# A change to a kernel

A Trainium2 kernel in raw Bass. Each change is traced through the code before it is run; then its result is given, and at the end why.

## The inputs

From the reference program:

~~~python
D_MODEL = 1024
BATCH = 1
SEQ = 256
DEPTH = 1
N_ATTN_HEADS = 8
HEAD_DIM = 64
D_ATTN = N_ATTN_HEADS * HEAD_DIM
MOBA_BLOCK = 256
MOBA_TOPK = 3
Q_CHUNK = 16
N_BUCKETS = 32
MAX_EXACT = N_BUCKETS // 2
MAX_DISTANCE = 128
D_LRU = D_MODEL // 2
N_LRU_BLOCKS = 8
LRU_BLOCK = D_LRU // N_LRU_BLOCKS
LRU_CONV_W = 4
LRU_C = 8.0
D_MIX = D_ATTN + D_LRU
D_IN_PROJ = 3 * D_ATTN + 2 * D_LRU
D_FF = 2816
FFN_CONV_W = 3
RMS_EPS = 1e-6
DEPTH_2 = 2
GRID_W = 64
NA_HEADS = 16
NA_HEAD_DIM = D_MODEL // NA_HEADS
NA_WIN_H = 8
NA_WIN_W = 16
MLA_HEADS = 16
MLA_Q_LORA = D_MODEL // 4
MLA_KV_LORA = D_MODEL // 8
MLA_NOPE = 64
MLA_ROPE = 32
MLA_V = 64
ROPE_THETA = 10000.0
Q_BLOCK = 128
FFN_DIM = 2816
N_EXPERTS = 8
TOP_K = 2
EXPERT_DIM = 1792
NORM_EPS = 1e-6
_drawn_inputs = setup_inputs
def setup_inputs(seed=0):
    out = dict(first_inputs(seed))
    for name, value in second_inputs(seed + 1).items():
        if name != "x":
            out[name + "_2"] = value
    return out
def setup_inputs(seed=0):
    import zlib
    import numpy as np
    out = dict(_drawn_inputs(seed))
    spreads = {}
    factors = {'b_r': 8.0,
     'b_i': 8.0,
     'b_conv_ffn': 3.061,
     'b_ada_2': 3.505,
     'na_rpb_2': 8.0,
     'mla_q_norm_2': 8.0,
     'mla_w_uq_2': 3.033,
     'mla_kv_norm_2': 8.0,
     'final_norm_2': 5.568}
    for name, (base, spread) in spreads.items():
        noise = np.random.default_rng([zlib.crc32(name.encode()), seed]).standard_normal(out[name].shape)
        drawn = base * np.exp(spread * noise) if base else spread * noise
        out[name] = __import__('jax').numpy.asarray(drawn.astype(out[name].dtype))
    for name, factor in factors.items():
        out[name] = (out[name] * factor).astype(out[name].dtype)
    return out
~~~

## The kernel

This version passes the check below. Parts that the changes do not touch are left out, as marked.

~~~python
import math
from contextlib import ExitStack
import numpy as np
import concourse.bass as bass
from concourse import mybir
F32 = mybir.dt.float32
F32R = mybir.dt.float32r
I32 = mybir.dt.int32
ALU = mybir.AluOpType
ACT = mybir.ActivationFunctionType
AXX = mybir.AxisListType.X
P = 128
S = 256
NT = S // P
D = 1024
KT = D // P
EPS = 1e-6
HD = 64
H1 = 8
DA = H1 * HD
DL = D // 2
LT = DL // P
NBK = 32
CW = 4
FF = 2816
FT = FF // P
GU_STEPS = FT // 2
DN_CHUNKS = FT // 2
H2 = 16
GW = 64
GR = S // GW
RPB_H, RPB_W = 15, 31
# ... lines 33 to 35 left out
NE = 8
# ... lines 37 to 42 left out
CHUNK = 2048
NRAW, NSPLIT, NADA = 4, 2, 2
MOE_RAW, MOE_SPLIT = NRAW + NADA, NSPLIT + 1
NHM = 4
N_PASS = 15
W_IN = 0
W_OUT = W_IN + 10
W_UP = W_OUT + 4
W_DOWN = W_UP + 2 * GU_STEPS
W_QKV = W_DOWN + DN_CHUNKS
W_NAO = W_QKV + 12
W_GU = W_NAO + 4
W_DN2 = W_GU + 2 * GU_STEPS
W_MDN = W_DN2 + DN_CHUNKS
W_UQ = W_MDN + 2
W_UKV = W_UQ + 2
W_MLO = W_UKV + 1
# ... lines 60 to 69 stand in the diff
        [("c", 8), ("g_pre_mix", 8), ("g_pre_ffn", 8), ("w_conv_lru", 16), ("b_conv_lru", 4), ("b_r", 4),
         ("b_i", 4), ("lam", 4), ("q_norm", 2), ("kv_norm", 1), ("b_conv_ffn", 44)],
        [("b_ada", 96)],
# ... lines 73 to 75 left out
    at = 0
# ... lines 77 to 86 left out
C_ID, C_IOTA, C_TRI, C_ONE = 0, 128, 256, 384
# ... lines 88 to 94 left out
def shape_constants():
# ... lines 96 to 101 left out
    col, key = (GW - 1 - i % GW)[:, None], np.arange(GW)[None, :]
    first = np.clip(col - 8, 0, GW - 16)
# ... lines 104 to 108 left out
    for at, f in ((C_COS, np.cos), (C_SIN, np.sin)):
# ... lines 110 to 125 left out
TURN_BANK = {s: 4 if s in (1, 3) else 0 for s in STAGES}
# ... lines 127 to 130 left out
class ExpertChunk:
    def __init__(self, base, reg=None, per=0):
        assert per % MOE_RAW == 0 and per % MOE_SPLIT == 0
        self.n = base if reg is None else base + reg * per
        at, part = base % MOE_RAW, base % MOE_SPLIT
# ... lines 136 to 143 left out
class Chain:
    def __init__(self, eng, sem):
        self.eng, self.sem, self.n = eng, sem, 0
    def count(self):
        return self.n
    def mark(self, ins):
        ins.then_inc(self.sem, 1)
        self.n += 1
        return self.count()
    def after(self, mark):
        self.eng.wait_ge(self.sem, mark)
    def link(self, ins):
        self.after(self.mark(ins))
def blocks(nc, a, out):
    ctx = ExitStack()
    with ctx:
        base = [(nc.sbuf_base + 63) // 64 * 64]
        def at(name, cols, dt=F32, offset=None, parts=P):
            if offset is None:
                offset = base[0]
                base[0] += (cols * 4 + 31) // 32 * 32
                assert base[0] <= nc.sbuf_usable_end, (name, base[0], nc.sbuf_usable_end)
            t = nc.alloc_sbuf_tensor_at(name, [parts, cols], dt, offset=offset)
            return t.ap() if hasattr(t, "ap") and callable(t.ap) else t[:, :]
        def room(cols):
            o = base[0]
            base[0] += cols * 4
            assert base[0] <= nc.sbuf_usable_end, base[0]
            return o
        sems = {}
        def sem(name):
            if name not in sems:
                sems[name] = ctx.enter_context(nc.semaphore(name))
            return sems[name]
# ... lines 178 to 180 left out
        ada_at = room(NADA * CHUNK)
        ada = at("ada", NADA * CHUNK, offset=ada_at).rearrange("p (s n) -> p s n", s=NADA)
        x = at("x", NT * D).rearrange("p (t n) -> p t n", t=NT)
        xn_at = room(NT * D)
        xn = at("xn", NT * D, offset=xn_at).rearrange("p (t n) -> p t n", t=NT)
        ahi_flat, alo_flat = at("ahi", KT * S, F32R), at("alo", KT * S, F32R)
        ahi, alo = (f.rearrange("p (k s) -> p k s", k=KT) for f in (ahi_flat, alo_flat))
# ... lines 188 to 194 stand in the diff
        vecs = at("vecs", VEC_COLS)
        cst = at("cst", C_ALL)
        small = at("small", 256)
        mod = at("mod", 4 * KT)
        hm = at("hm", NHM * S).rearrange("p (r s) -> p r s", r=NHM)
        union = base[0]
        here = [union]
        def u(name, cols, dt=F32, parts=P):
            o = here[0]
            here[0] += (cols * 4 + 31) // 32 * 32
            assert here[0] <= nc.sbuf_usable_end, (name, here[0], nc.sbuf_usable_end)
# ... lines 206 to 212 stand in the diff
            sbf = u(f"scores{tag}", 2 * 512).rearrange("p (r n) -> p r n", r=2)
            pbf = u(f"probs{tag}", 3 * 512).rearrange("p (r n) -> p r n", r=3)
            ptb = u(f"probsT{tag}", 2 * 512).rearrange("p (r n) -> p r n", r=2)
            return sbf, pbf, ptb
        here[0] = union
        core1 = core_buffers("1")
        qT1 = u("qT1", LT * S).rearrange("p (k s) -> p k s", k=LT)
        kT1 = u("kT1", LT * S).rearrange("p (k s) -> p k s", k=LT)
# ... lines 221 to 233 stand in the diff
        kT2 = u("kT2", KT * S).rearrange("p (k s) -> p k s", k=KT)
        v2 = u("v2", NT * D).rearrange("p (t n) -> p t n", t=NT)
        HB = H2 // 2
        bias2 = [u("bias2a", HB * 512), at("bias2b", HB * 512, offset=ada_at)]
        bias2 = [b.rearrange("p (h t n) -> p h t n", h=HB, t=NT) for b in bias2]
        here[0] = union
# ... lines 240 to 246 left out
        here[0] = union
# ... lines 248 to 271 left out
        core = {1: core1, 2: core2, 3: core3}
        ps = ctx.enter_context(nc.psum_tensor("ps", [P, 8, 512], F32))
        ident = cst[:, C_ID:C_ID + P]
        ones = cst[:, C_ONE:C_ONE + P]
# ... lines 276 to 288 left out
        def vec(name):
            _, _, n, col = VEC[name]
            return vecs[:, col:col + n]
        scratch = nc.dram_tensor("rel_table", [H1, 512], F32).ap()
# ... lines 293 to 345 left out
        hi_done, lo_done, mm_done = sem("hi_done"), sem("lo_done"), sem("mm_done")
        moe_hi, moe_lo, moe_mm = sem("moe_hi"), sem("moe_lo"), sem("moe_mm")
        ada_used = sem("ada_used")
        def attention_plan(n):
            causal = n == 1
            seg = [(0, 0, P), (1, P, S)] if causal else [(0, 0, S), (1, S, S)]
# ... lines 352 to 356 left out
        def _(sp):
            def load(c):
# ... lines 359 to 362 left out
                sp.dma_start(view(raws[ck.slot], k, n), dram_chunk(c)).then_inc(raw_in[ck.slot], 16)
            def load_expert(c, src, reg=None, per=0):
                ck = ExpertChunk(c, reg, per)
                if ck.first_use and ck.slot >= NRAW:
                    sp.wait_ge(sem("roped"), 1)
                elif ck.first_use:
                    sp.wait_ge(lo_done, 2 * (W_MOE + c - NRAW + 1))
                else:
                    sp.wait_ge(moe_lo, ck.n + 1)
                    if reg is not None:
                        sp.sem_inc(sem("sync_step"), 1)
                k, n = expert_shape(c)
                sp.dma_start(view(raws[ck.slot], k, n), src).then_inc(moe_in[ck.slot], 16)
            def load_ada(layer, j):
                g = layer * ADA_CHUNKS + j
                sp.wait_ge(ada_used, g + 1)
                part, k = j // KT, j % KT
# ... lines 380 to 397 stand in the diff
                return gu + c
            sp.dma_start(x, a["x"][0].rearrange("(t p) n -> p t n", p=P)).then_inc(sem("x_in"), 16)
            sp.dma_start(cst, a["consts"]).then_inc(sem("cst_in"), 16)
# ... lines 401 to 406 stand in the diff
                    rp = a["na_rpb_2"]
                    first = (hb * HB * RPB_H + i + 7 - r) * RPB_W + 15 - (GW - 1)
                    src = bass.AP(rp.tensor, rp.offset + first, [[1, GW], [RPB_H * RPB_W, HB], [1, GW]])
                    dst = bias2[hb][GW * (r % 2):GW * (r % 2) + GW, :, r // 2, i * GW:(i + 1) * GW]
                    sp.dma_start(dst, src).then_inc(sem(f"bias2_in{hb}"), 16)
            for c in range(at_, W_GU):
                load(c)
# ... lines 414 to 420 stand in the diff
            for c in range(at_, W_MOE):
                load(c)
            gu = a["moe_w_gu_2"][0].rearrange("e (k p) n -> p e k n", p=P)
            dn = a["moe_w_down_2"][0].rearrange("e (k p) n -> p e k n", p=P)
            def expert_chunk(c, e):
                if c < 16:
                    j, part, half = c // 4, c % 4 // 2, c % 2
# ... lines 428 to 433 left out
            sp.wait_ge(sem("experts_known"), 1)
            sp.wait_ge(lo_done, 2 * W_MOE)
            sp.wait_ge(sem("roped"), 1)
# ... lines 437 to 452 left out
        def _(pe):
# ... lines 454 to 497 left out
            def output_projection(first, k_all, bhi, blo, s, gated=None, after=None):
                def outs(t):
                    return [(n * 512, 512, ps[:, 4 + 2 * t + n, :]) for n in range(2)]
                for c in range(k_all // 2 - 1):
                    if gated:
                        pe.wait_ge(gated, c + 1)
                    for q in range(2):
                        begin(first + c, q)
                        k = 2 * c + q
                        for t in range(NT):
                            m = rows_block(first + c, q, 2, D, k, k == 0, False, bhi, blo, t, outs(t))
                        done(m)
                    if after:
                        after(c)
                c = k_all // 2 - 1
                if gated:
                    pe.wait_ge(gated, c + 1)
                begin(first + c, 1)
                for t in range(NT):
                    for q in range(2):
                        m = rows_block(first + c, q, 2, D, 2 * c + q, False, q == 1, bhi, blo, t, outs(t))
                    if t == 0:
                        m.then_inc(sem("tile_done"), 1)
                m.then_inc(mm_done, 2)
                if after:
                    after(c)
            def gate_up(gu, stage):
                for j in range(GU_STEPS):
                    pe.wait_ge(sem(f"gu_free{stage}"), j + 1)
# ... lines 527 to 563 stand in the diff
                        if i >= 2:
                            pe.wait_ge(sem("a_exp" if before else "a_sfree"), HEADS0[n] + i - 1)
                        if before:
# ... lines 567 to 617 left out
            def lru_gates(c):
                if c == 2:
                    pe.wait_ge(sem("rel_read"), 1)
                if c == 4:
                    pe.wait_ge(sem("wri_in"), 1)
                    pe.wait_ge(sem("xc_ready"), LT)
# ... lines 624 to 631 left out
            def head(ap):
                return lambda h: ap[HD * (h % 2):HD * (h % 2) + HD, h // 2, :]
# ... lines 634 to 660 stand in the diff
            rows_form(W_UKV, 1, 2048, ahi[:, 2:3], alo[:, 2:3], lambda t: [(n * 512, 512, ps[:, 4 * t + n, :]) for n in range(4)])
            pe.wait_ge(sem("ktok_ready"), 1)
# ... lines 663 to 787 left out
        def _(act):
            def split(c):
                ck = Chunk(c)
                act.wait_ge(raw_in[ck.slot], 16 * ck.loads)
                same = c < NSPLIT or chunk_shape(c) == chunk_shape(c - NSPLIT)
                for q in range(2):
                    if c >= NSPLIT:
                        act.wait_ge(mm_done, 2 * (c - NSPLIT) + (q + 1 if same else 2))
                    act.activation(part_of(whi[ck.half], c, q), part_of(raws[ck.slot], c, q), ACT.Copy).then_inc(hi_done, 1)
# ... lines 797 to 891 left out
            def attention(n, scale, side=None):
                heads, causal, seg = attention_plan(n)
                biased = n != 3
                for i in range(-1 if side else 0, heads + 5):
                    if side and 0 <= i + 1 < heads:
                        side(i + 1)
                    if 0 <= i < heads:
                        act.wait_ge(sem("a_max"), HEADS0[n] + i + 1)
                        if i >= 3:
                            act.wait_ge(sem("a_turned"), HEADS0[n] + i - 2)
                        for s, (qt, col, w) in enumerate(seg):
                            src = core[n][0][:, i % 2, col:col + w] if biased else ps[:, i % 2, col:col + w]
                            m = act.activation(core[n][1][:, i % 3, col:col + w], src, ACT.Exp,
                                               scale=1.0 if biased else scale,
                                               bias=(mx if biased else nmx)[:, i, qt:qt + 1],
                                               accum_out=sume[:, i, qt:qt + 1])
                        m.then_inc(sem("a_exp"), 1)
                    h = i - 2
                    if 0 <= h < heads:
                        act.wait_ge(sem("a_turned"), HEADS0[n] + h + 1)
                        if h >= 2:
                            act.wait_ge(sem("a_pv"), HEADS0[n] + h - 1)
                        w = 384 if causal else 512
                        o, src = core[n][2][:, h % 2, 0:w], ps[:, 2 + h % 2, 0:w]
                        if biased:
                            run = P if causal else GW
                            o, src = o.rearrange("p (b n) -> p b n", n=run), reversed_in(src, run)
                        act.activation(o, src, ACT.Copy)\
                            .then_inc(sem("a_pT"), 1)
                    h = i - 4
                    if 0 <= h < heads and h % 2 == 1:
                        j = h // 2
                        act.wait_ge(sem("a_pv"), HEADS0[n] + h + 1)
                        act.activation(ahi[:, j], ps[:, 4 + j % 2, 0:S], ACT.Copy).then_inc(sem("a_ohi"), 1)
# ... lines 926 to 928 left out
            def gate_biases(layer):
                for g in range(2):
                    src = a["b_ada_2"][layer:layer + 1, (2 + 3 * g) * D:(3 + 3 * g) * D].broadcast_to([P, D])
                    act.dma_start(gate_row[layer][g], src).then_inc(sem("gbias_in"), 16)
            def down(first, chunks):
                for c in range(chunks - 1):
                    split(first + c + 2)
            for k in range(LT):
                act.wait_ge(sem("lru_v"), k + 1)
                act.activation(lru[4][:, k], lru[4][:, k], ACT.Sqrt).then_inc(sem("lru_sqrt"), 1)
            attention(1, 1.0)
            for k in range(LT):
                act.wait_ge(sem("lru_out"), k + 1)
                act.activation(ahi[:, LT + k], lru[0][:, k], ACT.Copy).then_inc(sem("lru_hi"), 1)
# ... lines 943 to 946 left out
            act.dma_start(gvec, a["g_post_ffn"][0:1, :].broadcast_to([P, D])).then_inc(sem("gvec_in"), 16)
            turned(1)
            gate_biases(0)
            def ffn_conv(j, s):
                taps, b = vec("w_conv_ffn2"), vec("b_conv_ffn")
                for h in range(2):
                    for f in range(2):
# ... lines 954 to 974 stand in the diff
            split(W_QKV + 1)
            turned(2)
            for c in range(12):
                split(W_QKV + c + 2)
                act.wait_ge(mm_done, 2 * (W_QKV + c + 1))
# ... lines 980 to 988 left out
                act.activation(o, i, ACT.Copy).then_inc(sem("qkv2_free"), 1)
            attention(2, 1.0)
            down(W_NAO, 4)
            norm(3)
# ... lines 993 to 999 stand in the diff
            turned(4)
            split(W_UQ)
            split(W_UQ + 1)
            act.wait_ge(mm_done, 2 * W_UQ)
            act.wait_ge(sem("aT_ready"), TURN0[4] + KT)
            act.wait_ge(sem("mla_down"), 1)
# ... lines 1006 to 1010 left out
            act.activation(stm[:, 0:2], ssm[:, 0:2], ACT.Sqrt, scale=1.0 / QL, bias=epsc).then_inc(sem("stdm"), 1)
            act.activation(stm[:, 2:4], ssm[:, 2:4], ACT.Sqrt, scale=1.0 / KVL, bias=epsc).then_inc(sem("stdm"), 1)
# ... lines 1013 to 1090 left out
        def _(ve):
            own = Chain(ve, sem("ve_own"))
            def split(c):
                ck = Chunk(c)
                for q in range(2):
                    ve.wait_ge(hi_done, 2 * c + q + 1)
                    ve.tensor_tensor(part_of(wlo[ck.half], c, q), part_of(raws[ck.slot], c, q),
                                     part_of(whi[ck.half], c, q).bitcast(F32), ALU.subtract).then_inc(lo_done, 1)
# ... lines 1099 to 1110 left out
            def turned(s, scale, shift=None, tiles=KT, between=None):
                for k in range(tiles):
# ... lines 1113 to 1115 left out
                    src = ps[:, TURN_BANK[s] + k // 2, k % 2 * S:(k % 2 + 1) * S]
# ... lines 1117 to 1120 left out
                    m.then_inc(sem("modulated"), 1)
                    if between is not None and k == 3:
                        between()
# ... lines 1124 to 1130 stand in the diff
                    m = ve.tensor_scalar(o, ada[:, g % NADA], ck, None, ALU.mult)
                else:
                    ve.wait_ge(ada_used, g + NADA)
                    m = ve.scalar_tensor_tensor(o, ada[:, g % NADA], ck, o, ALU.mult, ALU.add)
                m.then_inc(ada_used, 1)
            ve.memset(epsc, EPS).then_inc(sem("eps_set"), 1)
            ve.sem_inc(ada_used, NADA)
            ve.sem_inc(moe_lo, MOE_RAW)
            ve.sem_inc(sem("pr_ready1"), 1)
            ve.sem_inc(sem("pr_ready3"), 1)
            ve.sem_inc(sem("gu_free1"), 2)
            ve.sem_inc(sem("gu_free3"), 2)
            z1 = own.mark(ve.memset(wr, 0.0))
            own.after(z1)
            ve.memset(wi, 0.0).then_inc(sem("wri_zero"), 1)
# ... lines 1146 to 1175 left out
            for c in range(10):
                split(c + 2)
                if c < 2:
                    for f in range(2):
                        k = 2 * c + f
                        ve.wait_ge(sem("tap3"), 2 * c + 2)
                        src = ps[:, 4 + c, f * S:(f + 1) * S]
# ... lines 1183 to 1187 left out
                                own.link(m)
                        m.then_inc(sem("xc_ready"), 1)
                    ve.wait_ge(sem("xc_ready"), 2 * c + 2)
# ... lines 1191 to 1196 stand in the diff
                ve.wait_ge(sem("exp_a"), k + 1)
# ... lines 1198 to 1208 stand in the diff
                        sc = ps[:, i % 2, 0:w_all]
                        if bias:
                            if i >= 2:
                                ve.wait_ge(sem("a_exp"), HEADS0[n] + i - 1)
                            src = core[n][0][:, i % 2, 0:w_all]
                            if n == 2:
                                ve.wait_ge(sem("bias2_masked"), 1 + i // HB)
# ... lines 1216 to 1218 left out
                        else:
                            src = sc
# ... lines 1221 to 1234 left out
                    if 0 <= h < heads and h % 2 == 1:
                        j = h // 2
                        ve.wait_ge(sem("a_ohi"), HEADS0[n] // 2 + j + 1)
                        ve.tensor_tensor(alo[:, j], ps[:, 4 + j % 2, 0:S], ahi[:, j].bitcast(F32), ALU.subtract)\
                            .then_inc(sem("a_out"), 1)
# ... lines 1240 to 1245 stand in the diff
                ve.tensor_tensor(lru[0][:, k], lru[5][:, k], lru[1][:, k], ALU.mult).then_inc(sem("lru_out"), 1)
            ve.wait_ge(sem("bias1_in"), 32)
            attention(1, HD ** -0.5, lambda i: bias1[:, i, :], lru_late)
            for k in range(LT):
                ve.wait_ge(sem("lru_hi"), k + 1)
                own.mark(ve.tensor_tensor(alo[:, LT + k], lru[0][:, k], ahi[:, LT + k].bitcast(F32), ALU.subtract))
# ... lines 1252 to 1259 stand in the diff
                    ve.wait_ge(sem("std"), NT * RMS0[f"r{s}"] + t + 1)
                    own.link(ve.reciprocal(rstd[:, t:t + 1], std[:, t:t + 1]))
                    o = ps[:, 4 + 2 * t:6 + 2 * t, :].rearrange("p b n -> p (b n)")
                    own.link(ve.scalar_tensor_tensor(xn[:, t], o, rstd[:, t:t + 1], gvec, ALU.mult, ALU.mult))
                    ve.tensor_tensor(x[:, t], x[:, t], xn[:, t], ALU.add).then_inc(sem("x_ready"), 1)
            def residual_gate(s, first):
                gate = gate_row[(s - 2) // 2][(s - 2) % 2]
                for t in range(NT):
                    if t == 0:
                        ve.wait_ge(sem("tile_done"), s + 1)
                    else:
                        ve.wait_ge(mm_done, 2 * first)
# ... lines 1272 to 1364 stand in the diff
            split(W_UQ + 1)
            ve.wait_ge(mm_done, 2 * W_UQ)
# ... lines 1367 to 1370 left out
            m.then_inc(sem("mla_down"), 1)
            ve.wait_ge(sem("mla_down"), 1)
# ... lines 1373 to 1376 left out
            for t in range(NT):
                own.mark(ve.tensor_scalar(xn[:, t, 0:QL], xn[:, t, 0:QL], rsm[:, t:t + 1], None, ALU.mult))
                ve.tensor_scalar(xn[:, t, QL:QL + KVL], xn[:, t, QL:QL + KVL], rsm[:, 2 + t:3 + t], None, ALU.mult)\
# ... lines 1380 to 1385 stand in the diff
            shape = [P, NT, NH3, 16]
            qr = qtok[:, :, :, HD:QKW].rearrange("p t h (i two) -> p t h i two", two=2)
            trig = [cst[:, at_:at_ + 32].rearrange("p (t o i) -> p t o i", t=NT, o=1).broadcast_to(shape)
# ... lines 1389 to 1397 left out
            ve.sem_inc(sem("roped"), 1)
# ... lines 1399 to 1564 left out
        def _(po):
            def turned(s, tiles=KT):
                for k in range(tiles):
                    po.wait_ge(sem("aT_hi"), TURN0[s] + k + 1)
                    po.tensor_tensor(alo[:, k], hm[:, k % NHM], ahi[:, k].bitcast(F32), ALU.subtract)\
                        .then_inc(sem("aT_ready"), 1)
            def attention(n):
                heads, causal, seg = attention_plan(n)
                for h in range(heads):
                    po.wait_ge(sem("a_rsum"), HEADS0[n] + h + 1)
                    for qt, col, w in seg:
# ... lines 1576 to 1603 stand in the diff
                mask = cst[:, C_NAM:C_NAM + GW].rearrange("p (o j) -> p o j", o=1).broadcast_to([P, HB * NT * GR, GW])
                v = bias2[hb].rearrange("p h t (i j) -> p (h t i) j", j=GW)
# ... lines 1606 to 1612 stand in the diff
            po.wait_ge(sem("mix_ready3"), 1)
            po.dma_start(rtr.rearrange("p (k e) -> p k e", k=KT), a["moe_w_router_2"][0].rearrange("(k p) e -> p k e", p=P))\
                .then_inc(sem("router_dma"), 16)
            po.dma_start(final_scale, a["final_norm_2"].rearrange("(o n) -> o n", o=1).broadcast_to([P, D])).then_inc(sem("final_in"), 16)
            po.wait_ge(sem("router_dma"), 16)
            po.sem_inc(sem("router_in"), 1)
            turned(5)
            def gathered_lo(count):
                po.wait_ge(sem("hc_hi"), count)
                po.tensor_tensor(hclo, hc, hchi.bitcast(F32), ALU.subtract).then_inc(sem("hc_ready"), 1)
            po.wait_ge(sem("experts_known"), 1)
# ... lines 1624 to 1660 left out
~~~

## The check

Each version is built for the chip and then run in the instruction-level simulator with its race detector on. The run must end, and the outputs must be finite and agree with the reference within bounds. A version can fail by a data race, a semaphore race, a deadlock, NaN or inf, wrong values, a read of memory that it has not written, or a refusal by the build. The simulator fills memory that was never written with NaN and refuses most reads of bytes that still belong to an earlier tile.

## Change 1, to the kernel above

~~~diff
--- before.py
+++ after.py
@@ -60,10 +60,10 @@
 W_MOE = W_MLO + 4
 ADA_CHUNKS = 24
 ADA_COLS = 2 * D
-ADA_MIX = 4
-ADA_EARLY = ADA_MIX + 1
-ADA_LATE = ADA_EARLY + GU_STEPS - 1
-SUM_AFTER = [2, 5, 9]
+ADA_FIRST = KT
+ADA_MIX = [[8, 9, 10], [0, 1, 2]]
+ADA_UP = [{2: 11, 5: 12, 8: 13}, {j: 3 + j for j in range(GU_STEPS)}]
+ADA_DOWN = 14
 VEC = {}
 def _plan_vectors():
     tiles = [
@@ -188,7 +188,8 @@
         raws = [raw[:, s] for s in range(NRAW)] + [ada[:, s] for s in range(NADA)]
         whi = [whi2[:, s] for s in range(NSPLIT)] + [ahi_flat]
         wlo = [wlo2[:, s] for s in range(NSPLIT)] + [alo_flat]
-        gates = at("gates", 2 * D).rearrange("p (g n) -> p g n", g=2)
+        gates_at = room(2 * D)
+        gates = at("gates", 2 * D, offset=gates_at).rearrange("p (g n) -> p g n", g=2)
         gvec = at("gvec", D)
         gate_row = [[gates[:, 0], gates[:, 1]], [gates[:, 0], gvec]]
         final_scale = gates[:, 1]
@@ -206,7 +207,7 @@
             return at(name, cols, dt, offset=o, parts=parts)
         ghi = u("ghi", FT * S, F32R).rearrange("p (k s) -> p k s", k=FT)
         glo = u("glo", FT * S, F32R).rearrange("p (k s) -> p k s", k=FT)
-        acc = u("acc", 6 * D)
+        acc_first1 = u("acc_first1", ADA_COLS)
         cv = at("cv", 2 * 2 * 2 * S, offset=xn_at)[:, 0:4 * S].rearrange("p (h f s) -> p h f s", h=2, f=2)
         pr = at("pr", 4 * S, offset=xn_at + 4 * S * 4)[:, 0:2 * S].rearrange("p (f s) -> p f s", f=2)
         def core_buffers(tag):
@@ -221,13 +222,16 @@
         v1 = u("v1", NT * DA).rearrange("p (t n) -> p t n", t=NT)
         bias1 = u("bias1", H1 * 384).rearrange("p (h n) -> p h n", h=H1)
         lru = [u(f"lru{n}", LT * S).rearrange("p (k s) -> p k s", k=LT) for n in range(6)]
+        acc_mid = at("acc_mid", ADA_COLS, offset=here[0] - ADA_COLS * 4)
+        acc_ends = u("acc_ends", ADA_COLS)
+        acc = [[acc_ends, acc_mid, acc_ends], [acc_first1, acc_mid, acc_ends]]
         here[0] = union
         rows = u("rows", 4 * P).rearrange("p (n c) -> p n c", n=4)
         here[0] = base[0]
-        wr = at("wr", LT * P, offset=ada_at).rearrange("p (k c) -> p k c", k=LT)
-        wi = at("wi", LT * P, offset=ada_at + LT * P * 4).rearrange("p (k c) -> p k c", k=LT)
-        tbl = at("tbl", 512, offset=ada_at + 2 * LT * P * 4, parts=8)
-        relb = at("relb", H1, offset=ada_at + 2 * LT * P * 4 + 2048, parts=NBK)
+        wr = at("wr", LT * P, offset=gates_at).rearrange("p (k c) -> p k c", k=LT)
+        wi = at("wi", LT * P, offset=gates_at + LT * P * 4).rearrange("p (k c) -> p k c", k=LT)
+        tbl = at("tbl", 512, offset=gates_at + 2 * LT * P * 4, parts=8)
+        relb = at("relb", H1, offset=gates_at + 2 * LT * P * 4 + 2048, parts=NBK)
         here[0] = union
         core2 = core_buffers("2")
         qT2 = u("qT2", KT * S).rearrange("p (k s) -> p k s", k=KT)
@@ -380,18 +384,19 @@
                 src = a["w_ada_2"][layer][k * P:(k + 1) * P, part * ADA_COLS:(part + 1) * ADA_COLS]
                 sp.dma_start(ada[:, g % NADA], src).then_inc(ada_in[g % NADA], 16)
             def load_ffn(gu, layer):
-                sp.wait_ge(sem(f"ada_free{layer}"), 1)
-                load_ada(layer, 0)
+                if layer:
+                    sp.wait_ge(sem("ada_free1"), 1)
                 for c in range(NRAW):
-                    load_ada(layer, 1 + c)
+                    if c < len(ADA_MIX[layer]):
+                        load_ada(layer, ADA_MIX[layer][c])
                     load(gu + c)
                 for j in range(GU_STEPS):
                     load(gu + NRAW + 2 * j)
                     load(gu + NRAW + 2 * j + 1)
-                    if ADA_EARLY + j < ADA_LATE:
-                        load_ada(layer, ADA_EARLY + j)
+                    if j in ADA_UP[layer]:
+                        load_ada(layer, ADA_UP[layer][j])
                 c = 2 * GU_STEPS + NRAW
-                for j in range(ADA_LATE, ADA_CHUNKS):
+                for j in range(ADA_DOWN, ADA_CHUNKS):
                     load(gu + c)
                     load_ada(layer, j)
                     c += 1
@@ -401,6 +406,8 @@
             sp.wait_ge(sem("rows_in"), 16 * ROW_DMAS)
             for c in range(W_UP):
                 load(c)
+                if NRAW <= c < NRAW + ADA_FIRST:
+                    load_ada(0, c - NRAW)
             at_ = load_ffn(W_UP, 0)
             def load_bias2(hb, r):
                 for i in range(GR):
@@ -414,7 +421,7 @@
                 n = c - (W_QKV + NRAW)
                 if n == 0:
                     sp.wait_ge(mm_done, 2 * W_QKV)
-                    sp.wait_ge(sem("gate_sum0"), 2)
+                    sp.wait_ge(ada_used, NADA + ADA_CHUNKS)
                 if 0 <= n < 2 * GR:
                     load_bias2(n // GR, n % GR)
             at_ = load_ffn(W_GU, 1)
@@ -527,37 +534,26 @@
                     for part in range(2):
                         columns_form(gu + 2 * j + part, [ps[:, 2 * (j % 2) + part, f * S:(f + 1) * S] for f in range(2)], ahi, alo,
                                      TURN0[stage] if j == part == 0 else None)
-            def modulation(layer):
-                def columns(n0, part):
-                    for n in range(KT):
-                        m = pe.matmul(ps[:, 0, n0 + n:n0 + n + 1], acc[:, (part * KT + n) * P:(part * KT + n + 1) * P],
-                                      ones[:, 0:1], start=True, stop=True)
-                    m.then_inc(sem(f"mod_turned{layer}"), 1)
-                def gate(g, n, bank):
-                    col = (2 + 3 * g) * D + n * 512
-                    pe.matmul(ps[:, bank, :], ones, acc[:, col:col + 512], start=True, stop=True).then_inc(sem(f"gate_sum{layer}"), 1)
-                def after(c):
-                    if c not in SUM_AFTER:
-                        return
-                    part = SUM_AFTER.index(c)
-                    pe.wait_ge(ada_used, NADA + ADA_CHUNKS * layer + KT * (part + 1))
-                    if part == 0:
-                        pe.wait_ge(sem(f"gu_free{1 + 2 * layer}"), GU_STEPS + 2)
-                        columns(0, 0)
-                        columns(KT, 1)
-                    elif part == 1:
-                        gate(0, 0, 1)
-                        gate(0, 1, 2)
-                        columns(2 * KT, 3)
-                    else:
-                        columns(3 * KT, 4)
-                        gate(1, 0, 3)
-                        pe.wait_ge(sem(f"gate_read{layer}"), 1)
-                        gate(1, 1, 1)
-                return after
-            def attention(n, q_ap, k_ap, v_ap, before=None):
+            def sum_columns(layer, seg, bank):
+                pe.wait_ge(ada_used, NADA + ADA_CHUNKS * layer + KT * (seg + 1))
+                for n in range(2 * KT):
+                    src, at_ = acc[layer][seg], n * P
+                    if seg:
+                        part = 3 + n // KT
+                        src, at_ = acc[layer][part // 2], part % 2 * D + n % KT * P
+                    m = pe.matmul(ps[:, bank, n:n + 1], src[:, at_:at_ + P], ones[:, 0:1], start=True, stop=True)
+                m.then_inc(sem(f"mod_sum{layer}"), 1)
+            def sum_gate(layer, g, bank):
+                part = 2 + 3 * g
+                for n in range(2):
+                    col = part % 2 * D + n * 512
+                    m = pe.matmul(ps[:, bank + n, :], ones, acc[layer][part // 2][:, col:col + 512], start=True, stop=True)
+                m.then_inc(sem(f"gate_sum{layer}"), 1)
+            def attention(n, q_ap, k_ap, v_ap, before=None, also=None):
                 heads, causal, seg = attention_plan(n)
                 for i in range(-1 if before else 0, heads + 3):
+                    if also:
+                        also(i)
                     if before and i + 1 < heads:
                         before(i + 1)
                     if 0 <= i < heads:
@@ -634,27 +630,47 @@
             attention(1, head(qT1), head(kT1), lambda h, kt: v1[:, kt, HD * h:HD * h + HD])
             pe.wait_ge(sem("mix_ready"), 1)
             output_projection(W_OUT, KT, ahi, alo, 0)
+            sum_columns(0, 0, 3)
             transposes(1)
+            pe.wait_ge(sem("mod_read0"), 1)
             gate_up(W_UP, 1)
-            output_projection(W_DOWN, FT, ghi, glo, 1, sem("gT_ready1"), modulation(0))
-            pe.wait_ge(sem("gate_read0"), 2)
+            output_projection(W_DOWN, FT, ghi, glo, 1, sem("gT_ready1"))
+            pe.wait_ge(sem("gu_free1"), GU_STEPS + 2)
+            sum_columns(0, 2, 0)
+            pe.wait_ge(sem("mod_read0"), 2)
             transposes(2)
             projection(W_QKV, 12, 8, "qkv2", 2)
             pe.wait_ge(sem("qkv2_free"), 12)
-            attention(2, head(qT2), head(kT2), lambda h, kt: v2[:, kt, HD * h:HD * h + HD])
+            def gates2(i):
+                if i == 1:
+                    sum_gate(0, 0, 6)
+                elif i == 9:
+                    pe.wait_ge(sem("gate_read0"), 1)
+                    sum_gate(0, 1, 6)
+            attention(2, head(qT2), head(kT2), lambda h, kt: v2[:, kt, HD * h:HD * h + HD], None, gates2)
             pe.wait_ge(sem("mix_ready2"), 1)
             output_projection(W_NAO, KT, ahi, alo, 2)
             transposes(3)
             gate_up(W_GU, 3)
-            output_projection(W_DN2, FT, ghi, glo, 3, sem("gT_ready3"), modulation(1))
-            pe.wait_ge(sem("gate_read1"), 2)
+            def shifts4(c):
+                if c == 1:
+                    pe.wait_ge(sem("gu_free3"), GU_STEPS + 2)
+                    sum_columns(1, 0, 0)
+            output_projection(W_DN2, FT, ghi, glo, 3, sem("gT_ready3"), shifts4)
+            sum_columns(1, 2, 1)
+            pe.wait_ge(sem("mod_read1"), 2)
             transposes(4)
             for c in range(2):
                 n = MLA_DN // 2
                 rows_form(W_MDN + c, KT, n, ahi, alo, lambda t: [(0, n, ps[:, 4 + t + 2 * c, 0:n])], TURN0[4] if c == 0 else None)
+            pe.wait_ge(sem("mla_down"), 1)
+            sum_gate(1, 0, 4)
+            sum_gate(1, 1, 6)
             transposes("m", 3)
             pe.wait_ge(sem("aT_ready"), TURN0["m"] + 3)
             for c in range(2):
+                if c == 1:
+                    pe.wait_ge(sem("gate_read1"), 2)
                 rows_form(W_UQ + c, 2, 768, ahi, alo,
                           lambda t: [(n * 384, 384, ps[:, 4 * c + 2 * t + n, 0:384]) for n in range(2)])
             pe.wait_ge(sem("uq_read"), 2)
@@ -954,21 +970,34 @@
                         k = (1 - h) * FT + f + 2 * j
                         m = act.activation(cv[:, h, f], ps[:, 2 * s + h, f * S:(f + 1) * S], ACT.Identity,
                                            scale=taps[:, k:k + 1], bias=b[:, k:k + 1])
-                m.then_inc(sem("tap2"), 1)
-                act.wait_ge(sem("conv_done"), j + 1)
-                act.activation(cv[:, 0], cv[:, 0], ACT.Gelu_apprx_tanh).then_inc(sem("gelu_done"), 1)
-            def gate_up(gu, stage):
+                        m.then_inc(sem("tap2"), 1)
+            def gated_hi(j, stage):
+                act.wait_ge(sem(f"pr_ready{stage}"), j + 2)
+                act.activation(ghi[:, 2 * j:2 * j + 2, :], pr, ACT.Copy).then_inc(sem(f"pr_hi{stage}"), 1)
+            def gate_up_conv(gu):
                 for j in range(GU_STEPS):
                     split(gu + 2 * j + 2)
+                    if j:
+                        act.wait_ge(sem("conv_done"), j)
+                        act.activation(cv[:, 0], cv[:, 0], ACT.Gelu_apprx_tanh).then_inc(sem("gelu_done"), 1)
+                        gated_hi(j - 1, 1)
                     split(gu + 2 * j + 3)
                     act.wait_ge(mm_done, 2 * (gu + 2 * j + 2))
-                    act.wait_ge(sem(f"pr_ready{stage}"), j + 1)
-                    if stage == 1:
-                        ffn_conv(j, j % 2)
-                    else:
-                        act.activation(cv[:, 0].rearrange("p f s -> p (f s)"), ps[:, 2 * (j % 2), :], ACT.Silu)\
-                            .then_inc(sem("silu_done"), 1)
-            gate_up(W_UP, 1)
+                    ffn_conv(j, j % 2)
+                act.wait_ge(sem("conv_done"), GU_STEPS)
+                act.activation(cv[:, 0], cv[:, 0], ACT.Gelu_apprx_tanh).then_inc(sem("gelu_done"), 1)
+                gated_hi(GU_STEPS - 1, 1)
+            def gate_up_silu(gu):
+                for j in range(GU_STEPS):
+                    split(gu + 2 * j + 2)
+                    if j:
+                        gated_hi(j - 1, 3)
+                    act.wait_ge(mm_done, 2 * (gu + 2 * j + 1))
+                    act.activation(cv[:, 0].rearrange("p f s -> p (f s)"), ps[:, 2 * (j % 2), :], ACT.Silu)\
+                        .then_inc(sem("silu_done"), 1)
+                    split(gu + 2 * j + 3)
+                gated_hi(GU_STEPS - 1, 3)
+            gate_up_conv(W_UP)
             down(W_DOWN, DN_CHUNKS)
             residual_rms(1, W_QKV)
             norm(2)
@@ -993,7 +1022,7 @@
             split(W_GU + 1)
             turned(3)
             gate_biases(1)
-            gate_up(W_GU, 3)
+            gate_up_silu(W_GU)
             down(W_DN2, DN_CHUNKS)
             norm(4)
             split(W_MDN + 1)
@@ -1124,7 +1153,7 @@
             def modulate_part(layer, j):
                 g = layer * ADA_CHUNKS + j
                 part, k = j // KT, j % KT
-                o = acc[:, part * ADA_COLS:(part + 1) * ADA_COLS]
+                o = acc[layer][part]
                 ck = vec("c")[:, k:k + 1]
                 ve.wait_ge(ada_in[g % NADA], 16 * (g // NADA + 1))
                 if k == 0:
@@ -1191,6 +1220,8 @@
                     ve.sem_inc(sem("in_free"), 1)
                 if c == 4:
                     decay()
+                if c >= 2:
+                    modulate_part(0, c - 2)
             ve.wait_ge(sem("in_free"), 10)
             ve.sem_inc(sem("qkv_ready"), 1)
             for k in range(LT):
@@ -1198,11 +1229,11 @@
                 own.link(ve.tensor_tensor(lru[5][:, k], lru[2][:, k], lru[2][:, k], ALU.mult))
                 own.link(ve.scalar_tensor_tensor(lru[4][:, k], lru[5][:, k], 1.0, lru[4][:, k], ALU.add, ALU.mult))
                 ve.tensor_scalar(lru[4][:, k], lru[4][:, k], -1.0, 0.0, ALU.mult, ALU.max).then_inc(sem("lru_v"), 1)
-            for k in range(LT):
-                own.link(ve.tensor_tensor(lru[3][:, k], lru[3][:, k], lru[0][:, k], ALU.mult))
-            def attention(n, scale, bias=None, late=None):
+            def attention(n, scale, bias=None, late=None, also=None):
                 heads, causal, seg = attention_plan(n)
                 for i in range(heads + 5):
+                    if also:
+                        also(i)
                     if i < heads:
                         ve.wait_ge(sem("a_score"), HEADS0[n] + i + 1)
                         w_all = 384 if causal else 512
@@ -1240,6 +1271,7 @@
                     if late and 0 <= i - 1 < LT:
                         late(i - 1)
             def lru_late(k):
+                own.link(ve.tensor_tensor(lru[3][:, k], lru[3][:, k], lru[0][:, k], ALU.mult))
                 ve.wait_ge(sem("lru_sqrt"), k + 1)
                 own.link(ve.tensor_tensor(lru[3][:, k], lru[3][:, k], lru[4][:, k], ALU.mult))
                 own.link(ve.tensor_tensor_scan(lru[5][:, k], lru[2][:, k], lru[3][:, k], 0.0, ALU.mult, ALU.add))
@@ -1252,8 +1284,6 @@
             own.after(own.count())
             ve.wait_ge(sem("a_out"), HEADS0[2] // 2)
             ve.sem_inc(sem("mix_ready"), 1)
-            ve.wait_ge(sem("mix_ready"), 1)
-            ve.sem_inc(sem("ada_free0"), 1)
             def residual_norm(s, loads):
                 ve.wait_ge(sem("gvec_in"), 16 * loads)
                 for t in range(NT):
@@ -1272,93 +1302,115 @@
                     o = ps[:, 4 + 2 * t:6 + 2 * t, :].rearrange("p b n -> p (b n)")
                     own.link(ve.tensor_tensor(xn[:, t], o, gate, ALU.mult))
                     ve.tensor_tensor(x[:, t], x[:, t], xn[:, t], ALU.add).then_inc(sem("x_ready"), 1)
-            def down(first, chunks, layer=None, j=0, end=ADA_CHUNKS, also=None):
+            def down(first, chunks, layer=None, pieces=(), also=None):
                 for c in range(chunks):
                     if also:
                         also(c)
                     if c < chunks - 1:
                         split(first + c + 2)
-                    if layer is not None and j + c < end:
-                        modulate_part(layer, j + c)
-            down(W_OUT, 4, 0, 0, ADA_MIX)
+                    if c < len(pieces):
+                        modulate_part(layer, pieces[c])
+            def shifts(layer, n):
+                ve.wait_ge(sem(f"mod_sum{layer}"), n + 1)
+                b = vec("b_ada")[:, layer * 6 * KT:(layer + 1) * 6 * KT]
+                bank = (0 if n else 3) if layer == 0 else n
+                for two in range(2):
+                    part = 3 * n + two
+                    m = own.mark(ve.scalar_tensor_tensor(
+                        mod[:, (2 * n + two) * KT:(2 * n + two + 1) * KT], ps[:, bank, two * KT:(two + 1) * KT],
+                        float(two), b[:, part * KT:(part + 1) * KT], ALU.add, ALU.add))
+                own.after(m)
+                ve.sem_inc(sem(f"mod_read{layer}"), 1)
+            def gate_rows(layer, g, bank):
+                ve.wait_ge(sem("gbias_in"), 32 * (layer + 1))
+                ve.wait_ge(sem(f"gate_sum{layer}"), g + 1)
+                o = gate_row[layer][g]
+                ve.tensor_tensor(o, o, ps[:, bank:bank + 2, :].rearrange("p b n -> p (b n)"), ALU.add)\
+                    .then_inc(sem(f"gate_read{layer}"), 1)
+            down(W_OUT, 4, 0, ADA_MIX[0])
             residual_norm(0, 1)
             norm(1)
+            shifts(0, 0)
             turned(1, vec("g_pre_ffn"), between=lambda: split(W_UP + 1))
-            for j in range(ADA_MIX, ADA_EARLY):
-                modulate_part(0, j)
             def taps(j):
-                ve.wait_ge(sem("tap2"), j + 1)
                 w01 = vec("w_conv_ffn01")
                 for d in (1, 2):
                     for h in range(2):
                         for f in range(2):
                             k = (2 - d) * 2 * FT + (1 - h) * FT + f + 2 * j
+                            if d == 1:
+                                ve.wait_ge(sem("tap2"), 4 * j + 2 * h + 2)
                             m = own.mark(ve.scalar_tensor_tensor(
                                 cv[:, h, f, d:S], ps[:, 2 * (j % 2) + h, f * S:f * S + S - d], w01[:, k:k + 1],
                                 cv[:, h, f, d:S], ALU.mult, ALU.add))
                     own.after(m)
                 ve.sem_inc(sem("conv_done"), 1)
                 ve.sem_inc(sem("gu_free1"), 1)
-            def gated(j):
-                ve.wait_ge(sem("silu_done"), j + 1)
-                up = ps[:, 2 * (j % 2) + 1, :].rearrange("p (f s) -> p f s", f=2)
-                ve.wait_ge(sem("pr_free3"), j + 1)
-                own.link(ve.tensor_tensor(pr, cv[:, 0], up, ALU.mult))
-                ve.sem_inc(sem("pr_ready3"), 1)
-                ve.sem_inc(sem("gu_free3"), 1)
-            def gate_up(gu, stage, layer):
+            def product(j, stage):
+                if stage == 1:
+                    ve.wait_ge(sem("gelu_done"), j + 1)
+                    other = cv[:, 1]
+                else:
+                    ve.wait_ge(sem("silu_done"), j + 1)
+                    ve.wait_ge(mm_done, 2 * (W_GU + 2 * j + 2))
+                    other = ps[:, 2 * (j % 2) + 1, :].rearrange("p (f s) -> p f s", f=2)
+                if j:
+                    ve.wait_ge(sem(f"gT_ready{stage}"), j)
+                ve.tensor_tensor(pr, cv[:, 0], other, ALU.mult).then_inc(sem(f"pr_ready{stage}"), 1)
+                if stage == 3:
+                    ve.wait_ge(sem("pr_ready3"), j + 2)
+                    ve.sem_inc(sem("gu_free3"), 1)
+            def gated_lo(j, stage):
+                ve.wait_ge(sem(f"pr_hi{stage}"), j + 1)
+                ve.tensor_tensor(glo[:, 2 * j:2 * j + 2, :], pr, ghi[:, 2 * j:2 * j + 2, :].bitcast(F32), ALU.subtract)\
+                    .then_inc(sem(f"gT_ready{stage}"), 1)
+            def gate_up_conv(gu):
                 for j in range(GU_STEPS):
                     split(gu + 2 * j + 2)
+                    if j:
+                        product(j - 1, 1)
+                    if j in ADA_UP[0]:
+                        modulate_part(0, ADA_UP[0][j])
+                    if j:
+                        gated_lo(j - 1, 1)
                     split(gu + 2 * j + 3)
-                    if stage == 1:
-                        taps(j)
-                    if ADA_EARLY + j < ADA_LATE:
-                        modulate_part(layer, ADA_EARLY + j)
-                    if stage == 3:
-                        gated(j)
-            def modulation(layer):
-                ve.wait_ge(sem(f"mod_turned{layer}"), 4)
-                b = vec("b_ada")[:, layer * 6 * KT:(layer + 1) * 6 * KT]
-                for n, part in enumerate((0, 1, 3, 4)):
-                    m = own.mark(ve.scalar_tensor_tensor(mod[:, n * KT:(n + 1) * KT], ps[:, 0, n * KT:(n + 1) * KT],
-                                                         1.0 if n % 2 else 0.0, b[:, part * KT:(part + 1) * KT], ALU.add, ALU.add))
-                own.after(m)
-            def gate_rows(layer, g):
-                ve.wait_ge(sem("gbias_in"), 32 * (layer + 1))
-                for n in range(2):
-                    ve.wait_ge(sem(f"gate_sum{layer}"), 2 * g + n + 1)
-                    o = gate_row[layer][g][:, n * 512:(n + 1) * 512]
-                    m = ve.tensor_tensor(o, o, ps[:, 1 + (2 * g + n) % 3, :], ALU.add)
-                m.then_inc(sem(f"gate_read{layer}"), 1)
-            def modulate(layer):
-                def also(c):
-                    if c == SUM_AFTER[1] + 2:
-                        gate_rows(layer, 0)
-                    elif c == DN_CHUNKS - 1:
-                        modulation(layer)
-                        gate_rows(layer, 1)
-                return also
-            gate_up(W_UP, 1, 0)
-            down(W_DOWN, DN_CHUNKS, 0, ADA_LATE, also=modulate(0))
+                    taps(j)
+                product(GU_STEPS - 1, 1)
+                gated_lo(GU_STEPS - 1, 1)
+            def gate_up_silu(gu):
+                for j in range(GU_STEPS):
+                    split(gu + 2 * j + 2)
+                    if j:
+                        gated_lo(j - 1, 3)
+                    if j in ADA_UP[1]:
+                        modulate_part(1, ADA_UP[1][j])
+                    split(gu + 2 * j + 3)
+                    product(j, 3)
+                gated_lo(GU_STEPS - 1, 3)
+            gate_up_conv(W_UP)
+            down(W_DOWN, DN_CHUNKS, 0, range(ADA_DOWN, ADA_CHUNKS))
             residual_norm(1, 2)
+            shifts(0, 1)
             norm(2)
             turned(2, mod[:, KT:2 * KT], mod[:, 0:KT], between=lambda: split(W_QKV + 1))
             for c in range(12):
                 split(W_QKV + c + 2)
-            attention(2, HD ** -0.5, lambda i: bias2[i // HB][:, i % HB].rearrange("p t n -> p (t n)"))
+            def gates2(i):
+                if i in (3, 11):
+                    gate_rows(0, i // 8, 6)
+            attention(2, HD ** -0.5, lambda i: bias2[i // HB][:, i % HB].rearrange("p t n -> p (t n)"), also=gates2)
             ve.wait_ge(sem("a_out"), HEADS0[3] // 2)
             ve.sem_inc(sem("mix_ready2"), 1)
             ve.wait_ge(sem("mix_ready2"), 1)
             ve.sem_inc(sem("ada_free1"), 1)
-            down(W_NAO, 4, 1, 0, ADA_MIX)
+            down(W_NAO, 4, 1, ADA_MIX[1])
             residual_gate(2, W_GU)
             norm(3)
             turned(3, mod[:, 3 * KT:4 * KT], mod[:, 2 * KT:3 * KT], between=lambda: split(W_GU + 1))
-            for j in range(ADA_MIX, ADA_EARLY):
-                modulate_part(1, j)
-            gate_up(W_GU, 3, 1)
-            down(W_DN2, DN_CHUNKS, 1, ADA_LATE, also=modulate(1))
+            gate_up_silu(W_GU)
+            down(W_DN2, DN_CHUNKS, 1, range(ADA_DOWN, ADA_CHUNKS), lambda c: shifts(1, 0) if c == 3 else None)
             residual_gate(3, W_MDN)
+            shifts(1, 1)
             norm(4)
             turned(4, mod[:, KT:2 * KT], mod[:, 0:KT], between=lambda: split(W_MDN + 1))
             split(W_UQ)
@@ -1380,6 +1432,8 @@
                     .then_inc(sem("xn_ready"), 1)
             own.after(own.count())
             turned("m", vecs[:, VEC["q_norm"][3]:VEC["q_norm"][3] + 3], None, 3)
+            gate_rows(1, 0, 4)
+            gate_rows(1, 1, 6)
             split(W_UKV)
             split(W_MLO)
             ve.wait_ge(sem("uq_read"), 2)
@@ -1576,28 +1630,10 @@
                         v = core[n][1][:, h % 3, col:col + w]
                         m = po.tensor_scalar(v, v, rsum[:, h, qt:qt + 1], 1.0, ALU.mult, ALU.mult)
                     m.then_inc(sem("a_norm"), 1)
-            def gate_up(stage):
-                for j in range(GU_STEPS):
-                    if stage == 1:
-                        po.wait_ge(sem("gelu_done"), j + 1)
-                        if j:
-                            po.wait_ge(sem("gT_ready1"), j)
-                        po.tensor_tensor(pr, cv[:, 0], cv[:, 1], ALU.mult).then_inc(sem("pr_ready1"), 1)
-                    po.wait_ge(sem(f"pr_ready{stage}"), j + 2)
-                    o = ghi[:, 2 * j:2 * j + 2, :]
-                    po.tensor_copy(o, pr).then_inc(sem(f"pr_hi{stage}"), 1)
-                    po.wait_ge(sem(f"pr_hi{stage}"), j + 1)
-                    po.tensor_tensor(glo[:, 2 * j:2 * j + 2, :], pr, o.bitcast(F32), ALU.subtract)\
-                        .then_inc(sem(f"gT_ready{stage}"), 1)
-                    if stage == 3:
-                        po.wait_ge(sem("gT_ready3"), j + 1)
-                        po.sem_inc(sem("pr_free3"), 1)
             po.wait_ge(sem("eps_set"), 1)
-            po.sem_inc(sem("pr_free3"), 1)
             turned(0)
             attention(1)
             turned(1)
-            gate_up(1)
             turned(2)
             for hb in range(2):
                 po.wait_ge(sem(f"bias2_in{hb}"), 16 * GR * GR)
@@ -1606,7 +1642,6 @@
                 po.tensor_tensor(v, v, mask, ALU.add).then_inc(sem("bias2_masked"), 1)
             attention(2)
             turned(3)
-            gate_up(3)
             turned(4)
             turned("m", 3)
             attention(3)
~~~

### Trace

1. The hunks in order.
 - Constants: SUM_AFTER goes; ADA_MIX and ADA_UP become chunk lists, and ADA_DOWN is the first chunk of down.
 - `gates` gets `gates_at`. `wr`, `wi`, `tbl`, `relb` move from `ada_at` to `gates_at`.
 - `acc` (6*D in the union) splits into `acc_first1`, `acc_mid`, `acc_ends`.
 - SP: layer 0's first 8 ada chunks load during W_IN; the bias2 gate becomes `ada_used >= NADA + 24`.
 - PE: `modulation` becomes `sum_columns`/`sum_gate`, on banks 3, 0, 1, 4-7.
 - ACT: the ghi copy moves from Pool; `tap2` counts per activation.
 - DVE: product, gated_lo, shifts, gate_rows, `lru_late`.
 - Pool: gate_up goes.

2. Ada chunk schedule. Layer 0: 0..7 in W_IN, 8, 9, 10 in the mix, 11, 12, 13 in up, 14..23 in down. Layer 1: 0, 1, 2, then 3..13 over j=0..10 (GU_STEPS = 22//2 = 11), then 14..23. Both lists cover 0..23 in order. DVE uses the same lists: `c >= 2` gives c-2 = 0..7 over c=2..9, `down(W_OUT, 4, 0, ADA_MIX[0])` takes three, ADA_UP at j = 2, 5, 8, then range(14,24) over 11 trips. The counts match.

3. Can SP block in W_IN? `load_ada(0, c-4)` at c=4..11 waits `ada_used >= g+1`. Start value is NADA=2, so g=0 and 1 pass and g=2 needs 3, after modulate 0. `ada_used` is bumped once per modulate. SP order: load(4), ada0, load(5), ada1, load(6), ada2 (needs modulate 0 at DVE c=2). DVE at c=2 first splits chunk 4, loaded already. g=7 needs ada_used 8, that is modulate 5 at c=7, whose split(9) was loaded before ada5. Load c=11 follows ada6, which needs modulate 4 (c=6, split 8). No cycle. In `load_ffn` up: j=2 loads chunks to gu+9, then ada 11, needing ada_used 12, modulate 9, which is in the W_OUT phase. Fine. In down, ada j precedes gu+c+1; DVE splits first+c+2 then modulates 14+c, and SP is four raw chunks ahead. Load of 16 needs modulate 14 at c=0. Closed.

4. Space and overlap of the modulation accumulators. `acc[0]` is [ends, mid, ends], so parts 0 and 2 share `acc_ends`. Part 2's first write, k==0, is g=16, in `down` of W_DOWN at c=2, after `sum_columns(0,0,3)`; its reader finished because `shifts(0,0)` waited `mod_sum0`. Good. k==0 waits `ada_in` and overwrites with no accumulate.
 `acc_mid` sits at here[0]-ADA_COLS*4 after lru5: 2*D = 2048 columns, and each lru is LT*S = 1024, so it covers lru4 and lru5. Part 1 begins at j=8, in down(W_OUT) c=0, after attention 1. lru readers: lru4 last read by DVE in lru_late, and by ACT sqrt before. lru5 is last read by DVE. DVE's own reads: `lru_out` tensor_tensor increments `lru_out`, and then DVE waited `lru_hi`, which ACT gives after `lru_out`. Ordered.
 `acc_ends` sits beyond lru, written from W_IN on. Does it fit? The union already held the 22*256*2+6144 = 17408-column layout; the new one is core1 (3584) + qT1, kT1, v1 (1024 each) + bias1 3072 + lru 6144 + 2048 = 17920 columns. The core2 section (3584 + 2048*3 + 4096 = 13824) is smaller.

5. Question: does `acc_ends` overlap ghi/glo? They take 11264 columns from union; acc_first1 runs to 13312. acc_mid spans 13824 to 15872 (3584+3072+3072+6144 = 15872), and acc_ends 15872 to 17920. No overlap. Among the printed sections the old top was 17408, and the new top is 512 columns (2048 bytes) higher; the limit cannot be formed, since core3 and the expert buffers are left out. bias2 at core2: 3584+2048+2048+2048+4096 = 13824, exactly acc_mid's start, so bias2a loading during acc's use in gate sums does not collide. That alignment explains why `sum_gate(0,...)` may run inside attention 2: it reads part 2 (acc_mid) and part 5 (acc_ends).

6. bias2b lies at `ada_at`, 8*512 = 4096 columns, exactly NADA*CHUNK. It waits `ada_used >= 26`, that is all 24 uses of layer 0. For bias2a in the union below 13824: it overlaps ghi/glo (gated by mm_done 2*W_QKV) and acc_first1 (layer 1 only). acc_first1, columns 11264 to 13312, overlaps bias2a (9728 to 13824); layer 1 part 0 starts after ada_free1. Closed.

7. `wr`, `wi`, `tbl`, `relb` over gates. gates is 2048 columns: wr 512, wi 512, tbl 512, relb 8, ending at 1544. First later writer: gate_biases(0) after turned(1), via ACT queue. lru_gates reads of wr/wi on PE finished before output projection. tbl's DRAM write and relb's matmul precede bias1. Ordered through mix_ready and onward. The wri DMA needs memset, unchanged.

8. PE `sum_columns(0,0,3)`: waits ada_used >= 2+8. Bank 3 is a transposed-probs bank of attention 1 (`ps[:, 2 + h % 2]`); ACT's reads precede mix_ready. TURN_BANK for stage 1 is 4, so transposes use 4-7. Output projection uses 4..7. gate_up at j=1 writes banks 2 and 3; PE waits mod_read0 >= 1. Good.
 `sum_columns(0,2,0)`: seg=2 needs ada_used 2+24. part 3 -> acc[1] offset D; part 4 -> acc[2] offset 0. Correct. Bank 0: gu_free1 >= 13 means DVE finished all. TURN_BANK for 2 is 0, so transposes(2) waits mod_read0 >= 2. Good.

9. sum_gate(0,0,6) at i==1 inside attention 2. PV output banks are 4 + j%2, so 4 and 5; scores 0,1; turned 2,3. Banks 6,7 were used by qkv2 projection; PE waited qkv2_free 12. DVE gate_rows at i=3 waits gate_sum0 1; PE i=1 needs scores only. At i=11 gate_rows waits gate_sum0 2 issued at PE i=9 after gate_read0. PE i=9 needs DVE i=3. Closed. gate_row[0][0] is gates[:,0], read in residual_gate(2) later on DVE: gate_rows increments gate_read0, and DVE's read follows through many waits (mix_ready2, a_out), without a direct wait on the write for g=1. PE waits gate_read0 1 only; for g=1 the next use is residual_gate(3), far off. Is that completion observed?

10. For gate g=1 of layer 0, value 2 of `gate_read0` is never waited. The read is gate_row[(3-2)//2][1] = gate_row[0][1], DVE in residual_gate(3), and gate_biases(1) on ACT rewrites gates[:,0] and gvec only. DVE's own chain: `own.link` after later instructions waits for completion of those; in-order completion on one engine then covers an earlier write. The Trainium skill states VectorE queues are strict FIFO, and a later waited instruction covers it. Layer 1: PE waits gate_read1 >= 2.

11. Gate_biases(1) writes gates[:,0] after turned(3), following residual_gate(2) reads. gvec was read in residual_norm(1). Closed. final_scale shares gates[:,1], loaded by Pool after mix_ready3, left as before.

12. gate_up_conv: ACT j: split, gelu(j-1) after conv_done j, gated_hi(j-1) waits pr_ready1 >= j+1 (seed 1, product j-1 gives j+1). Then ffn_conv(j) overwrites cv[:,0] and cv[:,1]; product j-1 read both, complete by pr_ready. ACT used to wait pr_ready1 j+1; now gated_hi covers it. PSUM: ACT reads banks 2s..; DVE taps d=2 runs without waiting? 
 Taps: `tap2` now counts 4 per j. d=1, h=0 waits 4j+2 and h=1 waits 4j+4, so each wait covers both f of that h. DVE reads bank 2s while ACT reads 2s+1, and `own.after(m)` closes d=1 before d=2 reuses cv.

13. Product: `gT_ready1 >= j` means glo j-1 has read pr, and pr_hi, awaited by gated_lo, covers ACT's read. Last trip j=10: ACT gelu after conv_done 11, product gives pr_ready1 12, gated_hi(10) waits 12. For silu, ACT waits mm_done for the first chunk only and reads bank 2*(j%2); PE writes the next bank. Product waits both, then frees with gu_free3: 2+11 = 13, matching `GU_STEPS + 2`. cv[:,0] is rewritten at j only after gated_hi(j-1). DVE and ACT issue orders interleave with no cycle.

14. Layer 1 tail: bank 0 at c=1 after gu_free3 13, bank 1 after the projection; transposes(4), banks 0-3, wait mod_read1 2. mod[0:2KT] is rewritten at c=3, after turned(2) consumed it. `sum_gate(1)` uses banks 4-7 after mla_down; W_UQ c=1 waits gate_read1 2. ACT's reads after mla_down (left out) may touch xn or PSUM; the printed lines do not show it. Likewise, whether core3 has early writes over acc_mid before sum_gate is not shown; the printed qtok work follows uq_read, and DVE reaches it after gate_rows.

15. `vec("c")` is now read at c=2 of W_IN, far earlier. Its writer is left out, but w_conv_lru from the same row tile is needed by c<2 as well. `lru_late` now multiplies lru3 by lru0 before the write of lru0, each linked.

16. Forecast: no fault follows from the printed lines. The riskiest access is sum_gate(1) reading acc_mid/acc_ends late and writing banks 4-7, closed by `pe.wait_ge(sem("mla_down"), 1)` and the `gate_read1` wait. Unseen MLA buffers and the early `c` leave some doubt.

Verdict before the run: it passes the check (chance of passing: 74 in 100).

### Result

The version passed the check. It also gave the right result on a Trainium2 chip.

## Why change 1 passed

A near version failed with a data race:

~~~text
PsumBankConflict: PSUM bank conflict (core 0): DVE READ(ps) and the earlier Activation READ(ps) both use PSUM bank 0, partitions 0-31, and nothing orders them: the earlier instruction is Activation instruction #159 and engine DVE is only synchronized with Activation instructions through #158.
Prior Instruction I-6832 : ACT Activation out=[dt.float32@cv_67_set+256:[[2048, 128], [1, 256]]] in=[dt.float32@ps_set+256:[[4096, 128], [1, 256]], dt.float32@vecs_59_set+82:[[331, 128], [1, 1]], dt.float32@vecs_59_set+310:[[331, 128], [1, 1]], 0] func=ActivationFunctionType.Identity  update:S[tap2]++1
[cut]
~~~

From that version to this one:

~~~diff
--- before.py
+++ after.py
@@ -1340,5 +1340,5 @@
                             k = (2 - d) * 2 * FT + (1 - h) * FT + f + 2 * j
                             if d == 1:
-                                ve.wait_ge(sem("tap2"), 4 * j + 2 * h + f + 1)
+                                ve.wait_ge(sem("tap2"), 4 * j + 2 * h + 2)
                             m = own.mark(ve.scalar_tensor_tensor(
                                 cv[:, h, f, d:S], ps[:, 2 * (j % 2) + h, f * S:f * S + S - d], w01[:, k:k + 1],
~~~

The easiest place to break is the tap hand-over in `gate_up_conv`. ACT now puts `.then_inc(sem("tap2"), 1)` on each of its four activations per step, so DVE may start while ACT is still reading. For one `h`, both activations (f=0 and f=1) read halves of one bank, `ps[:, 2 * s + h, ...]`.

DVE's `ve.wait_ge(sem("tap2"), 4 * j + 2 * h + 2)` releases only after both: at j=0, value 2 for bank 0 and value 4 for bank 1. DVE can then work on bank 0 while ACT reads bank 1. The d=2 pass needs no `tap2` wait, since it follows all of d=1.

The near version waited for `4 * j + 2 * h + f + 1`, which is 1 for the first tap. ACT's f=1 read of bank 0 was then unordered with DVE's read. The message names exactly that activation, with `cv_67_set+256` and `ps_set+256`, and says DVE was synchronized only through #158, not #159.

The columns are disjoint and both accesses are reads, but the deciding rule is per bank and quadrant. It stands in the message, and the Trainium skill's PSUM page says the same of ACT and DVE reads. Before the change, a single `tap2` increment after all four activations gave this order. The near version on a chip: not run.

The trace in hindsight. The forecast was right. Step 12 decided it: each wait "covers both f of that h", with DVE on bank 2s while ACT reads 2s+1, which is the line the near version lacks. Step 16 ranked `sum_gate(1)` as riskiest, while the near fault sat in `taps`. Steps 7, 9, 14 and 15 leaned partly on left-out lines: the `tbl` and `relb` users, the qkv2 banks, the MLA reads and the writer of `c`. Step 10 inferred in-order completion from strict FIFO, which the page does not state in those words. The passing run settles the left-out MLA and `c` doubts and the unformed space total of step 5 for this build.

To carry over. When a semaphore is split into finer increments so that a second engine may start earlier on PSUM, check that each wait covers every access the first engine still makes to that bank and quadrant, even reads of other columns.
